# A change to a kernel

A Trainium2 kernel in Tile for eight cores. Each change is traced through the code before it is run; then its result is given, and at the end why.

## The inputs

From the reference program:

~~~python
D_MODEL = 1024
BATCH = 1
SEQ = 2048
DEPTH = 1
GRID_W = 64
N_HEADS = 8
N_KV_HEADS = 2
HEAD_DIM = 64
GQA_GROUP = N_HEADS // N_KV_HEADS
ATTN_WIDTH = N_HEADS * HEAD_DIM
KV_WIDTH = N_KV_HEADS * HEAD_DIM
LRU_WIDTH = D_MODEL - ATTN_WIDTH
LRU_BLOCKS = 8
LRU_BLOCK = LRU_WIDTH // LRU_BLOCKS
LRU_C = 8.0
LRU_CONV_W = 4
D_FF = 3 * D_MODEL
FFN_CONV_W = 3
Q_BLOCK = 128
ROPE_THETA = 10000.0
EPS = 1e-6
IN_WIDTH = ATTN_WIDTH + 2 * KV_WIDTH + 2 * LRU_WIDTH
kernel_name = "hymba_attn_rglru_convffn_encoder"
_drawn_inputs = setup_float32
def setup_float32(seed: int = 0) -> dict:
    key = jax.random.key(0)
    ks = jax.random.split(key, 32)
    f32 = jnp.float32
    def nrm(k, shape, scale):
        return jax.random.normal(k, shape, f32) * scale
    def gain(k, shape):
        return 1.0 + 0.02 * jax.random.normal(k, shape, f32)
    def lam_init(k):
        u = jax.random.uniform(k, (DEPTH, LRU_WIDTH), f32, 0.9, 0.999)
        a = u ** (1.0 / LRU_C)
        return jnp.log(a) - jnp.log1p(-a)
    L = DEPTH
    return {
        "x": jax.random.normal(ks[0], (BATCH, SEQ, D_MODEL), f32),
        "norm1_g": gain(ks[1], (L, D_MODEL)),
        "w_in": nrm(ks[2], (L, D_MODEL, IN_WIDTH), D_MODEL ** -0.5),
        "q_norm_g": gain(ks[3], (L, HEAD_DIM)),
        "k_norm_g": gain(ks[4], (L, HEAD_DIM)),
        "lru_conv_w": nrm(ks[5], (L, LRU_CONV_W, LRU_WIDTH), LRU_CONV_W ** -0.5),
        "lru_conv_b": nrm(ks[6], (L, LRU_WIDTH), 0.01),
        "wa_f": nrm(ks[7], (L, LRU_BLOCKS, LRU_BLOCK, LRU_BLOCK), LRU_BLOCK ** -0.5),
        "ba_f": nrm(ks[8], (L, LRU_BLOCKS, LRU_BLOCK), 0.01),
        "wx_f": nrm(ks[9], (L, LRU_BLOCKS, LRU_BLOCK, LRU_BLOCK), LRU_BLOCK ** -0.5),
        "bx_f": nrm(ks[10], (L, LRU_BLOCKS, LRU_BLOCK), 0.01),
        "lam_f": lam_init(ks[11]),
        "wa_b": nrm(ks[12], (L, LRU_BLOCKS, LRU_BLOCK, LRU_BLOCK), LRU_BLOCK ** -0.5),
        "ba_b": nrm(ks[13], (L, LRU_BLOCKS, LRU_BLOCK), 0.01),
        "wx_b": nrm(ks[14], (L, LRU_BLOCKS, LRU_BLOCK, LRU_BLOCK), LRU_BLOCK ** -0.5),
        "bx_b": nrm(ks[15], (L, LRU_BLOCKS, LRU_BLOCK), 0.01),
        "lam_b": lam_init(ks[16]),
        "w_out": nrm(ks[17], (L, D_MODEL, D_MODEL), D_MODEL ** -0.5),
        "norm2_g": gain(ks[18], (L, D_MODEL)),
        "w_up": nrm(ks[19], (L, D_MODEL, 2 * D_FF), D_MODEL ** -0.5),
        "up_conv_w": nrm(ks[20], (L, FFN_CONV_W, 2 * D_FF), FFN_CONV_W ** -0.5),
        "up_conv_b": nrm(ks[21], (L, 2 * D_FF), 0.01),
        "w_down": nrm(ks[22], (L, D_FF, D_MODEL), D_FF ** -0.5),
        "final_g": gain(ks[23], (D_MODEL,)),
    }
def setup_float32(seed=0):
    import zlib
    import numpy as np
    out = dict(_drawn_inputs(seed))
    spreads = {}
    factors = {'norm1_g': 4.126,
     'q_norm_g': 8.0,
     'k_norm_g': 8.0,
     'ba_f': 43.027,
     'bx_f': 40.27,
     'ba_b': 47.772,
     'bx_b': 43.629,
     'norm2_g': 11.763,
     'up_conv_b': 22.38,
     'final_g': 8.447}
    for name, (base, spread) in spreads.items():
        noise = np.random.default_rng([zlib.crc32(name.encode()), seed]).standard_normal(out[name].shape)
        drawn = base * np.exp(spread * noise) if base else spread * noise
        out[name] = __import__('jax').numpy.asarray(drawn.astype(out[name].dtype))
    for name, factor in factors.items():
        out[name] = (out[name] * factor).astype(out[name].dtype)
    return out
def setup_inputs():
    return {k: jnp.asarray(v).astype(jnp.bfloat16) for k, v in setup_float32(0).items()}
~~~

## The kernel

This version passes the check below. Parts that the changes do not touch are left out, as marked.

~~~python
import numpy as np
import concourse.bass as bass
import concourse.tile as tile
from concourse import mybir
from concourse.libnrt import PhysicalAddress, logical_to_physical_core_id
from concourse.masks import make_identity
from concourse.replica_groups import get_dma_mask_from_physical
F32, BF = mybir.dt.float32, mybir.dt.bfloat16
ACT = mybir.ActivationFunctionType
ALU = mybir.AluOpType
AX = mybir.AxisListType
EPS = 1e-6
GROUPS = [list(range(8))]
# ... lines 14 to 23 left out
def _rope_tables():
# ... lines 25 to 27 left out
    for half, pos in enumerate((t // 64, t % 64)):
        ang = pos.astype(np.float32)[:, None] * inv[None, :].astype(np.float32)
        o = half * 32
        cos[:, o:o + 16] = cos[:, o + 16:o + 32] = np.cos(ang)
        sin[:, o:o + 16], sin[:, o + 16:o + 32] = -np.sin(ang), np.sin(ang)
    return np.concatenate([cos, sin], axis=1)
# ... lines 34 to 38 left out
class _Peer:
    def __init__(self, arm, rank):
        base = arm.logical - arm.logical % 8
        phys = logical_to_physical_core_id(base + rank, arm.node_id_4)
# ... lines 43 to 59 stand in the diff
        p = _Peer(arm, 0)
        cc.remote_dma_fused([bass.RemoteDMATransfer(
            dma_engine_mask=p.mask, srcs=[src],
            dsts=[bass.Dst(dst_of(me), rid=p.rid, pnc=p.pnc, write_sem=sem.sem)])])
        if me == 0:
            base = arm.logical
            n = 0
            for r in range(8):
                phys = logical_to_physical_core_id(base + r, arm.node_id_4)
                n += bin(get_dma_mask_from_physical(phys, int(arm) % 128)).count("1")
            cc.wait_inc(sem, n, acquire=acquire)
def kernel(tc, ins, outs):
    nc = tc.nc
    out = outs[0]
    pid = nc.sync.partition_id()
    gpid = nc.gpsimd.partition_id()
    rope_c = nc.inline_tensor(_rope_tables(), name="rope_tab")
    mask_c = nc.inline_tensor(_halo_mask(), name="halo_mask")
    x2d, w_in2, w_out2 = ins["x"][0], ins["w_in"][0], ins["w_out"][0]
    w_up2, w_down2 = ins["w_up"][0], ins["w_down"][0]
    from contextlib import ExitStack
    with ExitStack() as st:
# ... lines 82 to 93 stand in the diff
        fgb = wts.tile([128, 1024], BF, name="fgb")
        mixT = wts.tile([128, 2050], BF, name="mixT")
        rcv2 = [wts.tile([128, 8, 130], BF, name=f"rcv2_{h}") for h in range(2)]
        w_up_sb, w_dn = [], []
        def chunk(j):
            pool = st.enter_context(tc.tile_pool(name=f"chunk{j}", bufs=1, reuse_waits="tile"))
            w_up_sb.append(pool.tile([128, 2, 8, 768], BF, name=f"w_up{j}"))
            w_dn.append(pool.tile([128, 6, 1024], BF, name=f"w_dn{j}"))
        def load_chunk(j):
            for e in range(2):
                c0 = j * 768 + e * 3072
                nc.sync.dma_start(out=w_up_sb[j][:, e], in_=w_up2[:, c0:c0 + 768].rearrange("(k p) c -> p k c", p=128))
            nc.sync.dma_start(out=w_dn[j][:], in_=w_down2[j * 768:j * 768 + 768].rearrange("(i p) d -> p i d", p=128))
# ... lines 107 to 134 stand in the diff
        crow = const.tile([96, 2, 128], BF, name="crow")
        lpr = const.tile([128, 4], BF, name="lp")
        wd = const.tile([64, 4], BF, name="wd")
        mask = const.tile([128, 4], F32, name="mask")
        bda = const.tile([128, 128], BF, name="bda")
        bdx = const.tile([128, 128], BF, name="bdx")
        nc.vector.memset(bda[:], 0.0)
        nc.vector.memset(bdx[:], 0.0)
# ... lines 143 to 150 stand in the diff
            nc.gpsimd.dma_start(out=lpr[pr, 2:3], in_=ins["lam_" + t][0:1, :].rearrange("o p -> p o"))
            nc.gpsimd.dma_start(out=lpr[pr, 0:1], in_=ins["ba_" + t][0].rearrange("o p -> p o"))
            nc.gpsimd.dma_start(out=lpr[pr, 1:2], in_=ins["bx_" + t][0].rearrange("o p -> p o"))
            nc.gpsimd.dma_start(out=lpr[pr, 3:4], in_=ins["lru_conv_b"][0:1, :].rearrange("o p -> p o"))
# ... lines 155 to 161 stand in the diff
        nc.vector.memset(mhalf[:], -0.5)
# ... lines 163 to 171 stand in the diff
        nc.vector.tensor_copy(wdf[:], wd[:])
        la = const.tile([128, 4], F32, name="la")
        nc.scalar.activation(la[:, 0:1], lpf[:, 2:3], ACT.Abs)
        nc.scalar.activation(la[:, 1:2], la[:, 0:1], ACT.Exp, scale=-1.0)
        nc.scalar.activation(la[:, 2:3], la[:, 1:2], ACT.Ln, bias=1.0)
        nc.vector.scalar_tensor_tensor(la[:, 3:4], lpf[:, 2:3], 0.0, la[:, 2:3], op0=ALU.min, op1=ALU.subtract)
        cl = const.tile([128, 4], F32, name="cl")
        nc.vector.tensor_scalar(cl[:, 0:1], la[:, 3:4], 4.0, None, op0=ALU.mult)
        nc.vector.tensor_scalar(cl[:, 1:2], la[:, 3:4], 8.0, None, op0=ALU.mult)
        nc.vector.tensor_scalar(cl[:, 2:4], lpf[:, 0:2], 0.5, None, op0=ALU.mult)
        lnh = const.tile([128, 1], F32, name="lnh")
        nc.vector.memset(lnh[:], float(np.log(0.5)))
        dg = const.tile([64, 4, 128], BF, name="dg")
        for j in range(4):
            for h in range(2):
                nc.vector.tensor_scalar(dg[:, j, h * 64:h * 64 + 64], ident[0:64, 0:64], wdf[:, j:j + 1], None, op0=ALU.mult)
        sel = const.tile([128, 2, 128], BF, name="sel")
# ... lines 189 to 292 stand in the diff
        gate(crow[0:1, 0, 0:1])
        for j in range(4):
            src = ins["up_conv_w"][0, j] if j < 3 else ins["up_conv_b"][0]
            nc.sync.dma_start(out=crow[(j % 2) * 48:(j % 2) * 48 + 48, j // 2], in_=src.rearrange("(k p) -> k p", p=128))
        gate(w_out_sb[0:1, 0, 0:1])
        gate(w_out_sb[64:65, 0, 0:1])
        for h in range(2):
            nc.sync.dma_start(out=w_out_sb[h * 64:h * 64 + 64], in_=w_out2[h * 512:h * 512 + 512].rearrange("(r p) d -> p r d", p=64))
        for h in range(2):
            gate(xres[0:1, h, 0:1])
            nc.sync.dma_start(out=xres[:, h], in_=x2d[bass.ds(pid * 128 + h * 1024, 128), :])
# ... lines 304 to 312 left out
        for h in range(2):
            base = gpid * 128 + h * 1024
            for e, row in enumerate(((base + 2047) % 2048, (base + 128) % 2048)):
# ... lines 316 to 329 stand in the diff
        R = lpool.tile([128, 2048], F32, name="R")
# ... lines 331 to 454 stand in the diff
        def misc(shape, dt=F32):
            return pmp.tile(list(shape), dt, name="misc")
        pg2 = misc([128, 8], BF)
        nc.tensor.transpose(pg2[:], grow2[:], ident[0:8, 0:8])
        nc.vector.tensor_copy(gT[:, 8:16], pg2[:])
        cT = const.tile([128, 2, 96], F32, name="cT")
        for j in range(2):
            pc = misc([128, 96], BF)
            nc.tensor.transpose(pc[:], crow[:, j], ident[0:96, 0:96])
            nc.vector.tensor_copy(cT[:, j], pc[:])
        xhalo = const.tile([128, 2, 2, 8], BF, name="xhalo")
        pxh = misc([128, 32], BF)
        nc.tensor.transpose(pxh[:], xhrow[:], ident[0:32, 0:32])
        nc.vector.tensor_copy(xhalo[:].rearrange("p h e k -> p (h e k)"), pxh[:])
        ff = st.enter_context(tc.tile_pool(name="ff", bufs=1, side="right"))
        ff3 = st.enter_context(tc.tile_pool(name="ff3", bufs=4, side="right"))
# ... lines 471 to 473 left out
        def inv_rms(src, junk, tag):
            ss = ff.tile([128, 1], F32, name=tag)
            nc.scalar.activation(junk, src, ACT.Square, accum_out=ss[:])
            nc.gpsimd.tensor_scalar(ss[:], ss[:], 1.0 / 1024, EPS, op0=ALU.mult, op1=ALU.add)
            nc.gpsimd.tensor_tensor(ss[:], ss[:], mhalf[:, 0:1], op=ALU.pow)
            return ss
        def project(h):
            rc = rcv2[h]
            for n in range(2):
                px = misc([128, 512])
                for r in range(8):
                    nc.tensor.matmul(px[:], rc[:, r, 1:129], w_out_sb[:, r, n * 512:n * 512 + 512], start=(r == 0), stop=(r == 7))
                nc.vector.tensor_tensor(x1[h][:, n * 512:n * 512 + 512], px[:], xres[:, h, n * 512:n * 512 + 512], op=ALU.add)
            ss = inv_rms(x1[h][:], fin[h][:], f"ssx{h}")
            pha = misc([128, 8, 2])
            for d in range(8):
                for r in range(8):
                    nc.tensor.matmul(pha[:, d], w_out_sb[:, r, d * 128:d * 128 + 128], rc[:, r, 0:130:129], start=(r == 0), stop=(r == 7))
            xh = ff.tile([128, 2, 8], F32, name=f"xh{h}")
            nc.vector.tensor_tensor(xh[:], pha[:].rearrange("p d e -> p e d"), xhalo[:, h], op=ALU.add)
            sqh = ff.tile([128, 16], F32, name=f"sqh{h}")
            nc.vector.tensor_tensor(sqh[:], xh[:].rearrange("p e d -> p (e d)"), xh[:].rearrange("p e d -> p (e d)"), op=ALU.mult)
            psh = misc([128, 16])
            nc.tensor.matmul(psh[:], ones_f[:], sqh[:], start=True, stop=True)
            rh = ff.tile([128, 2], F32, name=f"rh{h}")
            nc.vector.tensor_reduce(rh[:], psh[:].rearrange("p (e d) -> p e d", e=2), axis=AX.X, op=ALU.add)
            nc.gpsimd.tensor_scalar(rh[:], rh[:], 1.0 / 1024, EPS, op0=ALU.mult, op1=ALU.add)
            nc.gpsimd.tensor_tensor(rh[:], rh[:], mhalf[:], op=ALU.pow)
            nc.vector.tensor_scalar(fin[h][:], x1[h][:], ss[:], None, op0=ALU.mult)
            pt = misc([128, 8, 128], BF)
            for k in range(8):
                nc.tensor.transpose(pt[:, k], fin[h][:, k * 128:k * 128 + 128], ident[:])
            nc.vector.tensor_tensor(h2T[h][:, :, 1:129], pt[:], gT[:, 8:16, None].to_broadcast([128, 8, 128]), op=ALU.mult)
            nc.vector.tensor_tensor(rh[:], rh[:], mask[:, h * 2:h * 2 + 2], op=ALU.mult)
            for e in range(2):
                nc.vector.scalar_tensor_tensor(h2T[h][:, :, e * 129], xh[:, e], rh[:, e:e + 1], gT[:, 8:16], op0=ALU.mult, op1=ALU.mult)
        def ffn(h, hooks):
            pd = pdp.tile([128, 1024], F32, name="pd")
            live = {}
            def up(i):
                pu = pup.tile([128, 2, 256], F32, name="pu")
                us = []
                for e in range(2):
                    for k in range(8):
                        nc.tensor.matmul(pu[:, e, 0:130], w_up_sb[i // 6][:, e, k, (i % 6) * 128:(i % 6) * 128 + 128], h2T[h][:, k], start=(k == 0), stop=(k == 7))
                    us.append(pu[:, e, 0:130])
                ys = []
                for e in range(2):
                    f = e * 24 + i
                    u = us[e]
                    y = ff3.tile([128, 128], F32, name=f"y{e}", bufs=3)
                    nc.scalar.activation(y[:], u[:, 1:129], ACT.Identity, scale=cT[:, 0, 48 + f:49 + f], bias=cT[:, 1, 48 + f:49 + f])
                    ys.append(y)
                for e in range(2):
                    f = e * 24 + i
                    u, y = us[e], ys[e]
                    nc.vector.scalar_tensor_tensor(y[:], u[:, 0:128], cT[:, 0, f:f + 1], y[:], op0=ALU.mult, op1=ALU.add)
                    yb = ff3.tile([128, 128], BF, name=f"yb{e}")
                    nc.vector.scalar_tensor_tensor(yb[:], u[:, 2:130], cT[:, 1, f:f + 1], y[:], op0=ALU.mult, op1=ALU.add)
                    live[i, e] = yb
            def act(i):
                gg = ff3.tile([128, 128], BF, name="gg")
                nc.scalar.activation(gg[:], live[i, 0][:], ACT.Gelu_apprx_tanh)
                gm = ff3.tile([128, 128], BF, name="gm")
                nc.vector.tensor_tensor(gm[:], gg[:], live[i, 1][:], op=ALU.mult)
# ... lines 539 to 554 left out
            nc.vector.tensor_tensor(x2[:], pd[:], x1[h][:], op=ALU.add)
            ss = inv_rms(x2[:], fin[h][:], f"ssf{h}")
            nc.vector.scalar_tensor_tensor(fin[h][:], x2[:], ss[:], fgb[:], op0=ALU.mult, op1=ALU.mult)
        def gather(h, gat):
# ... lines 559 to 568 stand in the diff
~~~

## The check

Each version is built for the chip and then run in the instruction-level simulator with its race detector on. The run must end, and the outputs must be finite and agree with the reference within bounds. A version can fail by a data race, a semaphore race, a deadlock, NaN or inf, wrong values, a read of memory that it has not written, or a refusal by the build. The simulator fills memory that was never written with NaN and refuses most reads of bytes that still belong to an earlier tile. Tile gives a tile its slot at its first write; tiles of one tag take their slots in the order in which the code first writes them, while other ready work may be reordered; a deadlock over slots is found when the kernel is built.

## Change 1, to the kernel above

~~~diff
--- before.py
+++ after.py
@@ -43,17 +43,32 @@
         pa = PhysicalAddress.from_phys(phys, node_id=arm.node_id_4)
         self.rank, self.rid, self.pnc = rank, pa.rid, pa.pnc
         self.mask = get_dma_mask_from_physical(int(arm) % 128, phys)
-def _engine_masks(peers, per):
-    free, got = 0xFFFF, {}
-    for p in sorted(peers, key=lambda p: bin(p.mask).count("1")):
-        m = 0
-        for e in range(16):
-            if (free & p.mask) >> e & 1 and bin(m).count("1") < per:
-                m |= 1 << e
-        assert bin(m).count("1") == per, (hex(p.mask), hex(free))
-        free &= ~m
-        got[p.rank] = m
-    return got
+def _engine_masks(peers):
+    for per in (4, 2, 1):
+        free, got = 0xFFFF, {}
+        for p in sorted(peers, key=lambda p: bin(p.mask).count("1")):
+            m = 0
+            for e in range(16):
+                if (free & p.mask) >> e & 1 and bin(m).count("1") < per:
+                    m |= 1 << e
+            free &= ~m
+            got[p.rank] = m
+        if all(bin(m).count("1") == per for m in got.values()):
+            return got, per
+    raise AssertionError("no engines")
+def _exchange(tc, cc, sem, group_of, src_of, dst_of, acquire):
+    for arm in tc.SwitchCoreId([mybir.EngineType.Pool], n=256):
+        me = arm.logical % 8
+        ranks = group_of(me)
+        peers = [_Peer(arm, r) for r in ranks]
+        masks, per = _engine_masks(peers)
+        cc.remote_dma_fused([
+            bass.RemoteDMATransfer(
+                dma_engine_mask=masks[p.rank],
+                pieces=[([src], [bass.Dst(dst, rid=p.rid, pnc=p.pnc, write_sem=sem.sem)])
+                        for src, dst in zip(src_of(k), dst_of(ranks.index(me)))])
+            for k, p in enumerate(peers)])
+        cc.wait_inc(sem, per * len(ranks), acquire=acquire)
 def _gather_to_0(tc, cc, sem, src, dst_of, acquire):
     for arm in tc.SwitchCoreId([mybir.EngineType.Pool], n=256):
         me = arm.logical % 8
@@ -82,12 +97,20 @@
         const = st.enter_context(tc.tile_pool(name="const", bufs=1))
         wts = st.enter_context(tc.tile_pool(name="wts", bufs=1))
         pst = ExitStack()
-        psum = pst.enter_context(tc.tile_pool(name="psum", bufs=3, space=bass.MemoryType.PSUM))
-        psmall = pst.enter_context(tc.tile_pool(name="psmall", bufs=2, space=bass.MemoryType.PSUM))
-        def big(dt=F32, shape=(128, 1024)):
-            return psum.tile(list(shape), dt, name="big")
-        def small(shape, dt=F32):
-            return psmall.tile(list(shape), dt, name="small")
+        P = bass.MemoryType.PSUM
+        mxp = pst.enter_context(tc.tile_pool(name="mxp", bufs=2, space=P))
+        exq = pst.enter_context(tc.tile_pool(name="exq", bufs=3, space=P))
+        smp = pst.enter_context(tc.tile_pool(name="smp", bufs=1, space=P))
+        smt = smp.tile([128, 4, 128], F32, name="smt")
+        sm_next = [0]
+        def mx():
+            return mxp.tile([128, 1024], F32, name="mx")
+        def ex(dt=F32):
+            return exq.tile([128, 512 if dt == F32 else 1024], dt, name="ex")
+        def sm(shape):
+            i = sm_next[0] % 4
+            sm_next[0] += 1
+            return smt[0:shape[0], i, 0:shape[1]]
         w_out_sb = wts.tile([128, 8, 1024], BF, name="w_out_sb")
         xres = wts.tile([128, 2, 1024], BF, name="xres")
         xhrow = wts.tile([32, 128], BF, name="xhrow")
@@ -107,28 +130,28 @@
         chunk(0)
         attx = ExitStack()
         att = attx.enter_context(tc.tile_pool(name="att", bufs=1, side="right"))
-        rcvq = att.tile([128, 8, 640], BF, name="rcvq")
-        rcvl = att.tile([128, 8, 256], BF, name="rcvl")
+        rcvq = att.tile([128, 4, 1280], BF, name="rcvq")
+        rcvl = att.tile([128, 4, 512], BF, name="rcvl")
         qaug = att.tile([65, 2048], BF, name="qaug")
         kaug = att.tile([65, 2048], BF, name="kaug")
         vaug = att.tile([128, 16, 65], BF, name="vaug")
         mcol = att.tile([128, 16], BF, name="mcol")
         ap2 = attx.enter_context(tc.tile_pool(name="ap2", bufs=2, side="right"))
-        ptp = attx.enter_context(tc.tile_pool(name="ptp", bufs=12, side="right"))
+        ptp = attx.enter_context(tc.tile_pool(name="ptp", bufs=24, side="right"))
         ph1 = ExitStack()
         p1 = ph1.enter_context(tc.tile_pool(name="p1", bufs=1, side="right"))
-        x_sb = p1.tile([128, 2, 1024], BF, name="x_sb")
-        wq_sb = p1.tile([128, 8, 768], BF, name="wq_sb")
-        wl_sb = p1.tile([128, 8, 1024], BF, name="wl_sb")
-        for a in range(2):
-            nc.sync.dma_start(out=x_sb[:, a], in_=x2d[bass.ds(pid * 256 + a * 128, 128), :])
-        def load_in(dst, c0, c1):
-            for hf in range(2):
-                nc.sync.dma_start(out=dst[:, hf * 4:hf * 4 + 4], in_=w_in2[hf * 512:hf * 512 + 512, c0:c1].rearrange("(k p) c -> p k c", p=128))
+        x_sb = p1.tile([128, 4, 1024], BF, name="x_sb")
+        wq_sb = p1.tile([128, 8, 384], BF, name="wq_sb")
+        wl_sb = p1.tile([128, 8, 512], BF, name="wl_sb")
+        r0 = pid % 4 * 512
+        for a in range(4):
+            nc.sync.dma_start(out=x_sb[:, a], in_=x2d[bass.ds(r0 + a * 128, 128), :])
+        def load_in(dst, c0, n, src):
+            nc.sync.dma_start(out=dst[:, :, c0:c0 + n], in_=w_in2[:, bass.ds(src, n)].rearrange("(k p) c -> p k c", p=128))
         nc.scalar.preload_act_table_set("natural_log_exp_and_others")
         ident = const.tile([128, 128], BF, name="ident")
         make_identity(nc, ident[:])
-        rope = p1.tile([128, 2, 128], F32, name="rope")
+        rope = p1.tile([128, 4, 128], F32, name="rope")
         g2 = p1.tile([128, 2, 64], BF, name="g2")
         grow = const.tile([8, 128], BF, name="grow")
         grow2 = const.tile([8, 128], BF, name="grow2")
@@ -143,8 +166,10 @@
         nc.scalar.dma_start(out=grow[:], in_=ins["norm1_g"][0].rearrange("(k p) -> k p", p=128))
         nc.scalar.dma_start(out=g2[:, 0], in_=ins["q_norm_g"][0:1, :].partition_broadcast(128))
         nc.scalar.dma_start(out=g2[:, 1], in_=ins["k_norm_g"][0:1, :].partition_broadcast(128))
-        nc.sync.dma_start(out=rope[:], in_=rope_c[bass.ds(pid * 256, 256), :].rearrange("(a p) d -> p a d", p=128))
-        load_in(wq_sb, 0, 768)
+        nc.sync.dma_start(out=rope[:], in_=rope_c[bass.ds(r0, 512), :].rearrange("(a p) d -> p a d", p=128))
+        load_in(wq_sb, 0, 256, pid // 4 * 256)
+        load_in(wq_sb, 256, 64, 512 + pid // 4 * 64)
+        load_in(wq_sb, 320, 64, 640 + pid // 4 * 64)
         nc.sync.dma_start(out=grow2[:], in_=ins["norm2_g"][0].rearrange("(k p) -> k p", p=128))
         for h, t in enumerate("fb"):
             pr = slice(h * 64, h * 64 + 64)
@@ -155,7 +180,8 @@
             nc.sync.dma_start(out=bda[pr, pr], in_=ins["wa_" + t][0, 0])
             nc.sync.dma_start(out=bdx[pr, pr], in_=ins["wx_" + t][0, 0])
         nc.sync.dma_start(out=wd[:], in_=ins["lru_conv_w"][0].rearrange("j p -> p j"))
-        load_in(wl_sb, 768, 1792)
+        load_in(wl_sb, 0, 256, 768 + pid // 4 * 256)
+        load_in(wl_sb, 256, 256, 1280 + pid // 4 * 256)
         eps_t = const.tile([128, 1], F32, name="eps_t")
         nc.vector.memset(eps_t[:], EPS)
         mhalf = const.tile([128, 2], F32, name="mhalf")
@@ -163,9 +189,9 @@
         ones_f = const.tile([128, 128], F32, name="ones_f")
         nc.vector.memset(ones_f[:], 1.0)
         gT = const.tile([128, 16], F32, name="gT")
-        pg = small([128, 8], BF)
-        nc.tensor.transpose(pg[:], grow[0:8], ident[0:8, 0:8])
-        nc.vector.tensor_copy(gT[:, 0:8], pg[:])
+        pg = sm([128, 8])
+        nc.tensor.matmul(pg, grow[:], ident[0:8, 0:8], start=True, stop=True)
+        nc.vector.tensor_copy(gT[:, 0:8], pg)
         lpf = const.tile([128, 4], F32, name="lpf")
         nc.vector.tensor_copy(lpf[:], lpr[:])
         wdf = const.tile([64, 4], F32, name="wdf")
@@ -189,104 +215,94 @@
         nc.vector.memset(sel[:], 0.0)
         nc.vector.tensor_copy(sel[0:64, 0, 64:128], ident[0:64, 0:64])
         nc.vector.tensor_copy(sel[64:128, 1, 64:128], ident[64:128, 64:128])
-        CS = p1.tile([128, 2, 2, 640], F32, name="CS")
-        CSs = p1.tile([128, 2, 2, 2, 64], F32, name="CSs")
+        CSs = p1.tile([128, 4, 2, 2, 64], F32, name="CSs")
+        CS = p1.tile([128, 4, 2, 320], F32, name="CS")
         for w in range(2):
             sc = (0.125, 1.0)[w]
-            nc.vector.scalar_tensor_tensor(CSs[:, :, 0, w], rope[:, :, 0:64], sc, g2[:, w, None].to_broadcast([128, 2, 64]).rearrange("p a d -> p a d"), op0=ALU.mult, op1=ALU.mult)
-            for a in range(2):
+            nc.vector.scalar_tensor_tensor(CSs[:, :, 0, w], rope[:, :, 0:64], sc, g2[:, w, None].to_broadcast([128, 4, 64]), op0=ALU.mult, op1=ALU.mult)
+            for a in range(4):
                 for e in range(2):
                     nc.vector.scalar_tensor_tensor(
                         CSs[:, a, 1, w].rearrange("p (u v i) -> p u v i", u=2, v=2)[:, :, e],
                         rope[:, a, 64:128].rearrange("p (u v i) -> p u v i", u=2, v=2)[:, :, e], sc,
                         g2[:, w].rearrange("p (u v i) -> p u v i", u=2, v=2)[:, :, 1 - e], op0=ALU.mult, op1=ALU.mult)
-        for a in range(2):
+        for a in range(4):
             for c in range(2):
-                for w, (h0, h1) in enumerate(((0, 8), (8, 10))):
-                    nc.gpsimd.tensor_copy(CS[:, a, c, h0 * 64:h1 * 64].rearrange("p (h d) -> p h d", d=64), CSs[:, a, c, w, None].to_broadcast([128, h1 - h0, 64]))
-        ss1 = p1.tile([128, 2], F32, name="ss1")
-        rs1 = p1.tile([128, 2], F32, name="rs1")
-        h_sb = p1.tile([128, 2, 1024], BF, name="h_sb")
-        hT = p1.tile([128, 8, 256], BF, name="hT")
-        for a in range(2):
-            nc.scalar.activation(h_sb[:, a], x_sb[:, a], ACT.Square, accum_out=ss1[:, a:a + 1])
+                nc.gpsimd.tensor_copy(CS[:, a, c, 0:256].rearrange("p (h d) -> p h d", d=64), CSs[:, a, c, 0, None].to_broadcast([128, 4, 64]))
+                nc.gpsimd.tensor_copy(CS[:, a, c, 256:320], CSs[:, a, c, 1])
+        ss1 = p1.tile([128, 4], F32, name="ss1")
+        rs1 = p1.tile([128, 4], F32, name="rs1")
+        h_sb = p1.tile([128, 4, 1024], BF, name="h_sb")
+        hT = p1.tile([128, 8, 512], BF, name="hT")
+        for a in range(4):
+            if a % 2:
+                nc.vector.scalar_tensor_tensor(h_sb[:, a], x_sb[:, a], 1.0, x_sb[:, a], op0=ALU.mult, op1=ALU.mult, accum_out=ss1[:, a:a + 1])
+            else:
+                nc.scalar.activation(h_sb[:, a], x_sb[:, a], ACT.Square, accum_out=ss1[:, a:a + 1])
+        for a in range(4):
             nc.scalar.activation(rs1[:, a:a + 1], ss1[:, a:a + 1], ACT.Ln, scale=1.0 / 1024, bias=eps_t[:])
             nc.scalar.activation(rs1[:, a:a + 1], rs1[:, a:a + 1], ACT.Exp, scale=-0.5)
             nc.vector.tensor_scalar(h_sb[:, a], x_sb[:, a], rs1[:, a:a + 1], None, op0=ALU.mult)
-        for a in range(2):
-            pT = small((128, 8, 128), BF)
-            for k in range(8):
-                nc.tensor.transpose(pT[:, k], h_sb[:, a, k * 128:k * 128 + 128], ident[:])
-            nc.vector.tensor_tensor(hT[:, :, a * 128:a * 128 + 128], pT[:], gT[:, 0:8, None].to_broadcast([128, 8, 128]), op=ALU.mult)
-        sndq = p1.tile([128, 8, 256], BF, name="sndq")
-        sndkv = p1.tile([128, 2, 384], BF, name="sndkv")
-        sndl = p1.tile([128, 8, 256], BF, name="sndl")
-        t1 = p1.tile([128, 2, 640], F32, name="t1")
-        t2 = p1.tile([128, 2, 640], F32, name="t2")
-        sq = p1.tile([128, 2, 640], F32, name="sq")
-        ssh = p1.tile([128, 20], F32, name="ssh")
-        qk = p1.tile([128, 2, 10, 2, 64], BF, name="qk")
-        pzs = []
-        for a in range(2):
-            pz = big()
-            pzs.append(pz)
-            for (c0, c1) in ((0, 512), (512, 768)):
+        for kp in range(4):
+            pT = ex(BF)
+            for e in range(2):
+                k = kp * 2 + e
+                for a in range(4):
+                    nc.tensor.transpose(pT[:, e * 512 + a * 128:e * 512 + a * 128 + 128], h_sb[:, a, k * 128:k * 128 + 128], ident[:])
+            nc.scalar.activation(hT[:, kp * 2], pT[:, 0:512], ACT.Copy, scale=gT[:, kp * 2:kp * 2 + 1])
+            nc.vector.tensor_scalar(hT[:, kp * 2 + 1], pT[:, 512:1024], gT[:, kp * 2 + 1:kp * 2 + 2], None, op0=ALU.mult)
+        sndq = p1.tile([128, 4, 512], BF, name="sndq")
+        sndkv = p1.tile([128, 768], BF, name="sndkv")
+        sndl = p1.tile([128, 4, 512], BF, name="sndl")
+        t1 = p1.tile([128, 4, 320], F32, name="t1")
+        t2 = p1.tile([128, 4, 320], F32, name="t2")
+        sq = p1.tile([128, 4, 320], F32, name="sq")
+        ssh = p1.tile([128, 4, 5], F32, name="ssh")
+        qk = p1.tile([128, 4, 5, 2, 64], BF, name="qk")
+        for ap in range(2):
+            pz = mx()
+            for a in (ap * 2, ap * 2 + 1):
+                z = pz[:, a % 2 * 512:a % 2 * 512 + 384]
                 for k in range(8):
-                    nc.tensor.matmul(pz[:, c0:c1], hT[:, k, a * 128:a * 128 + 128], wq_sb[:, k, c0:c1], start=(k == 0), stop=(k == 7))
-            nc.scalar.activation(sq[:, a], pz[:, 0:640], ACT.Square)
-            nc.scalar.copy(sndkv[:, :, 256 + a * 64:320 + a * 64], pz[:, 640:768].rearrange("p (g d) -> p g d", g=2))
-            nc.vector.tensor_tensor(t1[:, a], pz[:, 0:640], CS[:, a, 0], op=ALU.mult)
-            nc.vector.tensor_tensor(t2[:, a].rearrange("p (h v i) -> p h v i", v=2, i=16),
-                                    pz[:, 0:640].rearrange("p (h v i) -> p h v i", v=2, i=16)[:, :, ::-1],
-                                    CS[:, a, 1].rearrange("p (h v i) -> p h v i", v=2, i=16), op=ALU.mult)
-        nc.vector.tensor_reduce(ssh[:], sq[:].rearrange("p a (h d) -> p (a h) d", d=64), axis=AX.X, op=ALU.add)
-        nc.scalar.activation(ssh[:], ssh[:], ACT.Ln, scale=1.0 / 64, bias=eps_t[:])
-        nc.scalar.activation(ssh[:], ssh[:], ACT.Exp, scale=-0.5)
-        for a in range(2):
-            nc.vector.tensor_tensor(t1[:, a], t1[:, a], t2[:, a], op=ALU.add)
-            nc.vector.tensor_tensor(qk[:, a, :, 0], t1[:, a].rearrange("p (h d) -> p h d", d=64),
-                                    ssh[:, a * 10:a * 10 + 10, None].to_broadcast([128, 10, 64]), op=ALU.mult)
-            nc.gpsimd.tensor_copy(qk[:, a, :, 1], qk[:, a, :, 0])
-        for v in range(2):
-            for j2 in range(2):
-                px = big(F32, (128, 2, 256))
-                for j in range(2):
-                    c0 = v * 512 + (j2 * 2 + j) * 128
-                    for k in range(8):
-                        nc.tensor.matmul(px[:, j], wl_sb[:, k, c0:c0 + 128], hT[:, k], start=(k == 0), stop=(k == 7))
-                for o in range(2):
-                    dst = sndl[v * 64:v * 64 + 64].rearrange("p (j o) f -> p j o f", o=2)[:, j2 * 2:j2 * 2 + 2, o]
-                    nc.scalar.copy(dst, px[o * 64:o * 64 + 64])
-        def exchange(src_pieces, dst_of, sem, cc, acquire):
-            for arm in tc.SwitchCoreId([mybir.EngineType.Pool], n=256):
-                me = arm.logical % 8
-                peers = [_Peer(arm, r) for r in range(8)]
-                masks = _engine_masks(peers, 2)
-                cc.remote_dma_fused([
-                    bass.RemoteDMATransfer(
-                        dma_engine_mask=masks[p.rank],
-                        pieces=[([src], [bass.Dst(dst, rid=p.rid, pnc=p.pnc, write_sem=sem.sem)])
-                                for src, dst in zip(src_pieces(p.rank), dst_of(me))])
-                    for p in peers])
-            cc.wait_inc(sem, 16, acquire=acquire)
+                    nc.tensor.matmul(z, hT[:, k, a * 128:a * 128 + 128], wq_sb[:, k], start=(k == 0), stop=(k == 7))
+                nc.scalar.activation(sq[:, a], z[:, 0:320], ACT.Square)
+                nc.scalar.copy(sndkv[:, 512 + a * 64:576 + a * 64], z[:, 320:384])
+                nc.vector.tensor_tensor(t1[:, a], z[:, 0:320], CS[:, a, 0], op=ALU.mult)
+                nc.vector.tensor_tensor(t2[:, a].rearrange("p (h v i) -> p h v i", v=2, i=16),
+                                        z[:, 0:320].rearrange("p (h v i) -> p h v i", v=2, i=16)[:, :, ::-1],
+                                        CS[:, a, 1].rearrange("p (h v i) -> p h v i", v=2, i=16), op=ALU.mult)
+                nc.gpsimd.tensor_tensor(t1[:, a], t1[:, a], t2[:, a], op=ALU.add)
+            sl = slice(ap * 2, ap * 2 + 2)
+            nc.vector.tensor_reduce(ssh[:, sl].rearrange("p a h -> p (a h)"), sq[:, sl].rearrange("p a (h d) -> p (a h) d", d=64), axis=AX.X, op=ALU.add)
+            nc.scalar.activation(ssh[:, sl], ssh[:, sl], ACT.Ln, scale=1.0 / 64, bias=eps_t[:])
+            nc.scalar.activation(ssh[:, sl], ssh[:, sl], ACT.Exp, scale=-0.5)
+            for a in (ap * 2, ap * 2 + 1):
+                nc.vector.tensor_tensor(qk[:, a, :, 0], t1[:, a].rearrange("p (h d) -> p h d", d=64),
+                                        ssh[:, a, :, None].to_broadcast([128, 5, 64]), op=ALU.mult)
+                nc.gpsimd.tensor_copy(qk[:, a, :, 1], qk[:, a, :, 0])
         nc.gpsimd.memset(mixT[:, 0:1], 0.0)
         nc.gpsimd.memset(mixT[:, 2049:2050], 0.0)
         nc.gpsimd.memset(kaug[64:65, :], 1.0)
         nc.gpsimd.memset(vaug[:, :, 64:65], 1.0)
-        with tc.collective(replica_groups=GROUPS, shared_outs=[rcvl[:], rcvq[:]], sems=2) as cc:
-            exchange(lambda r: [sndl[:, r]], lambda me: [rcvl[:, me]], cc.sems[0], cc, [rcvl[:]])
-            pqs = [small((128, 4, 256), BF) for _ in range(2)]
-            for c in range(8):
-                for a in range(2):
-                    nc.tensor.transpose(pqs[c // 4][:, c % 4, a * 128:a * 128 + 128], qk[:, a, c].rearrange("p e d -> p (e d)"), ident[:])
-                if c % 4 == 3:
-                    nc.vector.tensor_copy(sndq[:, c - 3:c + 1], pqs[c // 4][:])
-            pk = small((128, 2, 256), BF)
-            for g in range(2):
-                for a in range(2):
-                    nc.tensor.transpose(pk[:, g, a * 128:a * 128 + 128], qk[:, a, 8 + g].rearrange("p e d -> p (e d)"), ident[:])
-            nc.vector.tensor_copy(sndkv[:, :, 0:256], pk[:])
-            exchange(lambda r: [sndq[:, r], sndkv[:, r // 4]], lambda me: [rcvq[:, me, 0:256], rcvq[:, me, 256:640]], cc.sems[1], cc, [rcvq[:]])
+        def half(me):
+            return [me // 4 * 4 + k for k in range(4)]
+        def xryr(v):
+            for j in range(2):
+                px = ex()
+                for k in range(8):
+                    nc.tensor.matmul(px[:], wl_sb[:, k, v * 256 + j * 128:v * 256 + j * 128 + 128], hT[:, k], start=(k == 0), stop=(k == 7))
+                for o in range(2):
+                    nc.scalar.copy(sndl[v * 64:v * 64 + 64, j * 2 + o], px[o * 64:o * 64 + 64])
+        with tc.collective(replica_groups=GROUPS, shared_outs=[rcvl[:], rcvq[:]], sems=2, stream="in") as cc:
+            for c in (4, 0, 1, 2, 3):
+                pq = ex(BF)
+                for a in range(4):
+                    nc.tensor.transpose(pq[:, a * 128:a * 128 + 128], qk[:, a, c].rearrange("p e d -> p (e d)"), ident[:])
+                nc.vector.tensor_copy(sndkv[:, 0:512] if c == 4 else sndq[:, c], pq[:, 0:512])
+            _exchange(tc, cc, cc.sems[0], half, lambda k: [sndq[:, k], sndkv[:]], lambda j: [rcvq[:, j, 0:512], rcvq[:, j, 512:1280]], [rcvq[:]])
+            xryr(0)
+            xryr(1)
+            _exchange(tc, cc, cc.sems[1], half, lambda k: [sndl[:, k]], lambda j: [rcvl[:, j]], [rcvl[:]])
         ph1.close()
         def gate(dst):
             nc.gpsimd.tensor_copy(dst, rcvq[0:1, 0, 0:1])
@@ -316,14 +332,13 @@
                 nc.gpsimd.dma_start(out=xhrow[(h * 2 + e) * 8:(h * 2 + e) * 8 + 8], in_=x2d[bass.ds(row, 1), :].rearrange("o (k p) -> (o k) p", p=128))
         nc.gpsimd.dma_start(out=mask[:], in_=mask_c[bass.ds(gpid, 1), :].partition_broadcast(128))
         nc.gpsimd.dma_start(out=fgb[:], in_=ins["final_g"][None, :].partition_broadcast(128))
+        ET = mybir.EngineType
+        ms = ExitStack()
+        ms.enter_context(tc.manual_schedule(engines={ET.PE, ET.Activation, ET.DVE}))
         lr = ExitStack()
         lpool = lr.enter_context(tc.tile_pool(name="lru", bufs=1, side="right"))
         xrp = lpool.tile([64, 2052], BF, name="xrp")
-        nc.vector.memset(xrp[:, 0:2], 0.0)
-        nc.vector.memset(xrp[:, 2050:2052], 0.0)
-        nc.vector.tensor_copy(xrp[:, 2:2050].rearrange("p (r t) -> p r t", r=8), rcvl[0:64])
         gy = lpool.tile([128, 2048], BF, name="gy")
-        nc.scalar.activation(gy[64:128], rcvl[64:128].rearrange("p r t -> p (r t)"), ACT.Gelu_apprx_tanh)
         xc = lpool.tile([128, 2048], BF, name="xc")
         xc_rev = xc[64:128, ::-1]
         Aa = lpool.tile([128, 2048], F32, name="A")
@@ -331,124 +346,166 @@
         U = lpool.tile([128, 2048], F32, name="U")
         I_ = lpool.tile([128, 2048], BF, name="I_")
         H = lpool.tile([128, 2048], BF, name="H")
-        for hh in range(2):
-            pc = big()
+        Hb = H[:, ::-1]
+        nc.gpsimd.memset(xrp[:, 0:2], 0.0)
+        nc.gpsimd.memset(xrp[:, 2050:2052], 0.0)
+        nc.gpsimd.tensor_copy(xrp[:, 2:2050].rearrange("p (r t) -> p r t", r=4), rcvl[0:64])
+        def hs(hh):
+            return slice(hh * 1024, hh * 1024 + 1024)
+        def lru_gelu():
+            nc.scalar.activation(gy[64:128], rcvl[64:128].rearrange("p r t -> p (r t)"), ACT.Gelu_apprx_tanh)
+        def lru_conv(hh):
+            pc = mx()
             for n in range(2):
                 t0 = hh * 1024 + n * 512
                 for j in range(4):
                     nc.tensor.matmul(pc[:, n * 512:n * 512 + 512], dg[:, j], xrp[:, t0 + j:t0 + j + 512], start=(j == 0), stop=(j == 3))
-            nc.vector.tensor_scalar(xc[0:64, hh * 1024:hh * 1024 + 1024], pc[0:64], lpf[0:64, 3:4], None, op0=ALU.add)
-            nc.scalar.activation(xc_rev[:, hh * 1024:hh * 1024 + 1024], pc[64:128], ACT.Identity, bias=lpf[64:128, 3:4])
-        for hh in range(2):
-            hs = slice(hh * 1024, hh * 1024 + 1024)
+            nc.vector.tensor_scalar(xc[0:64, hs(hh)], pc[0:64], lpf[0:64, 3:4], None, op0=ALU.add)
+            nc.scalar.activation(xc_rev[:, hs(hh)], pc[64:128], ACT.Identity, bias=lpf[64:128, 3:4])
+        def lru_gate(hh):
             for w, (dst, b) in enumerate(((R, 2), (I_, 3))):
-                pr = big()
+                pr = mx()
                 for n in range(2):
                     t0 = hh * 1024 + n * 512
                     nc.tensor.matmul(pr[:, n * 512:n * 512 + 512], (bda, bdx)[w][:], xc[:, t0:t0 + 512], start=True, stop=True)
-                nc.scalar.activation(dst[:, hs], pr[:], ACT.Tanh, scale=0.5, bias=cl[:, b:b + 1])
-        nc.vector.tensor_copy(qaug[0:64].rearrange("p (r t) -> p r t", r=8), rcvq[0:64, :, 0:256])
-        nc.vector.tensor_copy(kaug[0:64].rearrange("p (r t) -> p r t", r=8), rcvq[0:64, :, 256:512])
-        nc.gpsimd.tensor_copy(vaug[:, :, 0:64].rearrange("p (r a) d -> p r a d", a=2), rcvq[:, :, 512:640].rearrange("p r (a d) -> p r a d", a=2))
-        def max_pass(q0, nq):
-            for qt in range(q0, q0 + nq):
-                m2 = ap2.tile([128, 2], F32, name="m2")
-                for hh in range(2):
-                    ps = big()
-                    for n in range(2):
-                        rp = slice(n * 64, n * 64 + 64)
-                        r0 = hh * 4 + n * 2
-                        nc.tensor.matmul(ps[:, n * 512:n * 512 + 512],
-                                         rcvq[rp, qt // 2, (qt % 2) * 128:(qt % 2) * 128 + 128],
-                                         rcvq[rp, r0:r0 + 2, 256:512], start=True, stop=True)
-                    nc.vector.tensor_reduce(m2[:, hh:hh + 1], ps[:], axis=AX.X, op=ALU.max)
-                nc.vector.tensor_reduce(mcol[:, qt:qt + 1], m2[:], axis=AX.X, op=ALU.max, negate=True)
-            pm = small([1, 512], BF)
-            for q in range(nq):
-                nc.tensor.transpose(pm[:, q * 128:q * 128 + 128], mcol[:, q0 + q:q0 + q + 1], ident[:])
-            nc.vector.tensor_copy(qaug[64:65, q0 * 128:(q0 + nq) * 128], pm[:, 0:nq * 128])
-        def exp_pass(q0, nq):
-            w = nq * 128
-            per = 512 // w
-            PT = []
-            for k0 in range(0, 16, 2 * per):
-                ps = big()
-                for n in range(2):
-                    for i in range(per):
-                        kt = k0 + n * per + i
-                        nc.tensor.matmul(ps[:, n * 512 + i * w:n * 512 + i * w + w], kaug[:, kt * 128:kt * 128 + 128],
-                                         qaug[:, q0 * 128:q0 * 128 + w], start=True, stop=True)
-                pt = ptp.tile([128, 2, 512], BF, name="PT")
-                nc.scalar.activation(pt[:, :, 0:per * w], ps[:].rearrange("p (a q) -> p a q", a=2)[:, :, 0:per * w], ACT.Exp)
-                PT.append(pt)
-            def get(kt, q):
-                o = (kt % per) * w + q * 128
-                return PT[kt // (2 * per)][:, (kt // per) % 2, o:o + 128]
-            return get
-        def av_pass(q0, nq, get):
-            for q in range(nq):
-                po = small([128, 65])
-                for kt in range(16):
-                    nc.tensor.matmul(po[:], get(kt, q), vaug[:, kt], start=(kt == 0), stop=(kt == 15))
-                rc = ap2.tile([128, 1], F32, name="rc")
-                nc.vector.reciprocal(rc[:], po[:, 64:65])
-                ao = ap2.tile([128, 64], BF, name="ao")
-                nc.vector.tensor_scalar(ao[:], po[:, 0:64], rc[:], None, op0=ALU.mult)
-                pt = small([64, 128], BF)
-                nc.tensor.transpose(pt[:], ao[:], ident[:])
-                t0 = 1 + (q0 + q) * 128
-                nc.vector.tensor_copy(mixT[0:64, t0:t0 + 128], pt[:])
-        blocks = [(0, 4), (4, 4), (8, 1), (9, 4), (13, 3)]
-        max_pass(*blocks[0])
-        tc.keep_in_program_order(nc.scalar.preload_act_table_set("natural_log_exp_and_others"))
-        nc.scalar.activation(Aa[:], R[:], ACT.Exp, scale=cl[:, 0:1], bias=cl[:, 0:1])
-        nc.scalar.activation(R[:], R[:], ACT.Exp, scale=cl[:, 1:2], bias=cl[:, 1:2])
-        nc.vector.tensor_scalar(I_[:], I_[:], 1.0, None, op0=ALU.add)
-        nc.gpsimd.tensor_tensor(U[:], I_[:], xc[:], op=ALU.mult)
-        nc.vector.tensor_scalar(R[:], R[:], 1.0 - 2.0 ** -23, None, op0=ALU.min)
-        nc.scalar.activation(R[:], R[:], ACT.Ln, scale=-1.0, bias=1.0)
-        nc.scalar.activation(R[:], R[:], ACT.Exp, scale=0.5, bias=lnh[:])
-        nc.gpsimd.memset(R[:, 0:1], 0.5)
-        nc.gpsimd.tensor_tensor(U[:], U[:], R[:], op=ALU.mult)
-        g0 = exp_pass(*blocks[0])
-        max_pass(*blocks[1])
-        nc.vector.tensor_tensor_scan(H[:], Aa[:], U[:], 0.0, op0=ALU.mult, op1=ALU.add)
-        av_pass(*blocks[0], g0)
-        g1 = exp_pass(*blocks[1])
-        Hb = H[:, ::-1]
-        for hh in range(2):
-            ph = big()
+                nc.scalar.activation(dst[:, hs(hh)], pr[:], ACT.Tanh, scale=0.5, bias=cl[:, b:b + 1])
+        def lru_a(hh):
+            nc.scalar.activation(R[:, hs(hh)], R[:, hs(hh)], ACT.Exp, scale=cl[:, 1:2], bias=cl[:, 1:2])
+            nc.vector.tensor_scalar(R[:, hs(hh)], R[:, hs(hh)], 1.0 - 2.0 ** -23, None, op0=ALU.min)
+            nc.vector.tensor_scalar(I_[:, hs(hh)], I_[:, hs(hh)], 1.0, None, op0=ALU.add)
+            nc.gpsimd.tensor_tensor(U[:, hs(hh)], I_[:, hs(hh)], xc[:, hs(hh)], op=ALU.mult)
+        def lru_a0(hh):
+            nc.scalar.activation(Aa[:, hs(hh)], R[:, hs(hh)], ACT.Exp, scale=cl[:, 0:1], bias=cl[:, 0:1])
+        def lru_mult(hh):
+            nc.scalar.activation(R[:, hs(hh)], R[:, hs(hh)], ACT.Ln, scale=-1.0, bias=1.0)
+            nc.scalar.activation(R[:, hs(hh)], R[:, hs(hh)], ACT.Exp, scale=0.5, bias=lnh[:])
+            if hh == 0:
+                nc.gpsimd.memset(R[:, 0:1], 0.5)
+            nc.gpsimd.tensor_tensor(U[:, hs(hh)], U[:, hs(hh)], R[:, hs(hh)], op=ALU.mult)
+        def lru_scan(hh):
+            nc.vector.tensor_tensor_scan(H[:, hs(hh)], Aa[:, hs(hh)], U[:, hs(hh)], H[:, 1023:1024] if hh else 0.0, op0=ALU.mult, op1=ALU.add)
+        def lru_out(hh):
+            ph = mx()
             for n in range(2):
                 t0 = hh * 1024 + n * 512
                 nc.tensor.matmul(ph[:, n * 512:n * 512 + 512], sel[:, 0], H[:, t0:t0 + 512], start=True, stop=False)
                 nc.tensor.matmul(ph[:, n * 512:n * 512 + 512], sel[:, 1], Hb[:, t0:t0 + 512], start=False, stop=True)
-            nc.vector.tensor_tensor(mixT[64:128, 1 + hh * 1024:1025 + hh * 1024], ph[64:128], gy[64:128, hh * 1024:hh * 1024 + 1024], op=ALU.mult)
+            nc.vector.tensor_tensor(mixT[64:128, 1 + hh * 1024:1025 + hh * 1024], ph[64:128], gy[64:128, hs(hh)], op=ALU.mult)
+        nc.gpsimd.tensor_copy(vaug[:, :, 0:64].rearrange("p (r a) d -> p r a d", a=4), rcvq[:, :, 1024:1280].rearrange("p r (a d) -> p r a d", a=4))
+        def augment():
+            nc.vector.tensor_copy(qaug[0:64].rearrange("p (r t) -> p r t", r=4), rcvq[0:64, :, 0:512])
+            nc.vector.tensor_copy(kaug[0:64].rearrange("p (r t) -> p r t", r=4), rcvq[0:64, :, 512:1024])
+        def max_tile(qt):
+            m2 = ap2.tile([128, 2], F32, name="m2")
+            for hh in range(2):
+                ps = mx()
+                for n in range(2):
+                    rp = slice(n * 64, n * 64 + 64)
+                    nc.tensor.matmul(ps[:, n * 512:n * 512 + 512], rcvq[rp, qt // 4, qt % 4 * 128:qt % 4 * 128 + 128],
+                                     rcvq[rp, hh * 2 + n, 512:1024], start=True, stop=True)
+                nc.vector.tensor_reduce(m2[:, hh:hh + 1], ps[:], axis=AX.X, op=ALU.max)
+            nc.vector.tensor_reduce(mcol[:, qt:qt + 1], m2[:], axis=AX.X, op=ALU.max, negate=True)
+        def max_row(qt):
+            pm = sm([1, 128])
+            nc.tensor.matmul(pm, mcol[:, qt:qt + 1], ident[:], start=True, stop=True)
+            nc.vector.tensor_copy(qaug[64:65, qt * 128:qt * 128 + 128], pm)
+        PTs = {}
+        def exp_part(b, lo, hi):
+            q0, nq = blocks[b]
+            w = nq * 128
+            per = 512 // w
+            for k0 in range(lo, hi, per):
+                ps = ex()
+                for i in range(per):
+                    kt = k0 + i
+                    nc.tensor.matmul(ps[:, i * w:i * w + w], kaug[:, kt * 128:kt * 128 + 128], qaug[:, q0 * 128:q0 * 128 + w], start=True, stop=True)
+                pt = ptp.tile([128, 512], BF, name="PT")
+                nc.scalar.activation(pt[:, 0:per * w], ps[:, 0:per * w], ACT.Exp)
+                for i in range(per):
+                    PTs[b, k0 + i] = (pt, i * w)
+        def av_tile(b, q):
+            q0, nq = blocks[b]
+            po = sm([128, 65])
+            for kt in range(16):
+                pt, o = PTs[b, kt]
+                nc.tensor.matmul(po, pt[:, o + q * 128:o + q * 128 + 128], vaug[:, kt], start=(kt == 0), stop=(kt == 15))
+            rc = ap2.tile([128, 1], F32, name="rc")
+            nc.vector.reciprocal(rc[:], po[:, 64:65])
+            ao = ap2.tile([128, 64], BF, name="ao")
+            nc.vector.tensor_scalar(ao[:], po[:, 0:64], rc[:], None, op0=ALU.mult)
+            return ao
+        def av_out(b, q, ao):
+            pt = sm([64, 128])
+            nc.tensor.matmul(pt, ao[:], ident[:], start=True, stop=True)
+            t0 = 1 + (blocks[b][0] + q) * 128
+            nc.scalar.copy(mixT[0:64, t0:t0 + 128], pt)
+        def av(b, qs):
+            for q in qs:
+                av_out(b, q, av_tile(b, q))
+        blocks = [(0, 2), (2, 4), (6, 3), (9, 4), (13, 3)]
+        def mix_exchange(h, cc):
+            _exchange(tc, cc, cc.sems[h], lambda me: list(range(8)),
+                      lambda r: [mixT[:, h * 1024 + r * 128:h * 1024 + r * 128 + 130]], lambda j: [rcv2[h][:, j]], [rcv2[h][:]])
+        def M(*qts):
+            for qt in qts:
+                max_tile(qt)
+                if qt:
+                    max_row(qt - 1)
+        M(0, 1, 2)
+        augment()
+        exp_part(0, 0, 8)
+        M(3)
+        exp_part(0, 8, 16)
+        M(4)
+        lru_gelu()
+        lru_conv(0)
+        lru_conv(1)
+        M(5)
+        lru_gate(0)
+        M(6)
+        lru_gate(1)
+        nc.scalar.preload_act_table_set("natural_log_exp_and_others")
+        lru_a0(0)
+        lru_a(0)
+        lru_a0(1)
+        lru_a(1)
+        exp_part(1, 0, 4)
+        M(7)
+        av(0, (0, 1))
+        lru_mult(0)
+        lru_mult(1)
+        exp_part(1, 4, 10)
+        M(8)
+        exp_part(1, 10, 16)
+        M(9)
+        lru_scan(0)
+        exp_part(2, 0, 8)
+        lru_scan(1)
+        av(1, (0, 1, 2, 3))
+        exp_part(2, 8, 16)
+        lru_out(0)
+        lru_out(1)
+        M(10)
+        av(2, (0, 1, 2))
+        with tc.collective(replica_groups=GROUPS, shared_outs=[r[:] for r in rcv2], sems=2) as cc:
+            mix_exchange(0, cc)
+            M(11, 12, 13)
+            exp_part(3, 0, 8)
+            M(14)
+            exp_part(3, 8, 16)
+            M(15)
+            max_row(15)
+            av(3, (0, 1, 2, 3))
+            exp_part(4, 0, 16)
+            av(4, (0, 1, 2))
+            mix_exchange(1, cc)
         lr.close()
         chunk(2)
         load_chunk(2)
-        max_pass(*blocks[2])
-        g2 = exp_pass(*blocks[2])
-        av_pass(*blocks[1], g1)
-        max_pass(*blocks[3])
-        av_pass(*blocks[2], g2)
-        g3 = exp_pass(*blocks[3])
-        max_pass(*blocks[4])
-        def mix_exchange(h, cc):
-            def sl(r):
-                t0 = h * 1024 + r * 128
-                return [mixT[:, t0:t0 + 130]]
-            exchange(sl, lambda me: [rcv2[h][:, me]], cc.sems[h], cc, [rcv2[h][:]])
-        with tc.collective(replica_groups=GROUPS, shared_outs=[r[:] for r in rcv2], sems=2) as cc:
-            mix_exchange(0, cc)
-            av_pass(*blocks[3], g3)
-            g4 = exp_pass(*blocks[4])
-            av_pass(*blocks[4], g4)
-            mix_exchange(1, cc)
         attx.close()
         pst.close()
         chunk(3)
         load_chunk(3)
-        P = bass.MemoryType.PSUM
         pdp = st.enter_context(tc.tile_pool(name="pdp", bufs=1, space=P, reuse_waits="tile"))
         pup = st.enter_context(tc.tile_pool(name="pup", bufs=4, space=P, reuse_waits="tile"))
         pmp = st.enter_context(tc.tile_pool(name="pmp", bufs=2, space=P, reuse_waits="tile"))
@@ -559,10 +616,9 @@
             with tc.collective(replica_groups=GROUPS, shared_outs=[gat], sems=1, stream=f"gather{h}") as cc:
                 _gather_to_0(tc, cc, cc.sems[0], fin[h][:], lambda me: gat[:, me], [gat])
             nc.sync.dma_start(out=out[0, h * 1024:h * 1024 + 1024, :].rearrange("(r p) d -> p r d", p=128), in_=gat)
-        ET = mybir.EngineType
-        with tc.manual_schedule(engines={ET.PE, ET.Activation, ET.DVE}):
-            project(0)
-            ffn(0, {12: lambda: project(1)})
-            gather(0, w_out_sb[:])
-            ffn(1, {})
+        project(0)
+        ffn(0, {12: lambda: project(1)})
+        gather(0, w_out_sb[:])
+        ffn(1, {})
+        ms.close()
         gather(1, w_up_sb[0][:].rearrange("p e k c -> p (e k c)")[:, 0:8192].rearrange("p (r d) -> p r d", r=8))
~~~

### Trace

1. The diff, hunk by hunk.
 - `_engine_masks` tries 4, 2 and 1 engines per peer. `_exchange` sends to a group and waits `per * len(ranks)` inside each core arm.
 - PSUM pools become `mxp`, `exq` and one `smt` tile shared by `sm()`.
 - `rcvq`, `rcvl`, `x_sb`, `wq_sb`, `wl_sb` and `rope` change to 512 tokens and half the columns per core.
 - `pg` becomes a matmul.
 - Phase 1 (norm, projection, rope, transposes) is rewritten, with two exchanges in halves of four cores.
 - The LRU and attention become small functions, issued in a hand order under `manual_schedule` on PE, Activation and DVE.
 - The tail closes `ms` after `ffn(1, {})`.

2. PSUM space. `mx` is [128,1024] F32, two banks, times 2 = 4. `ex` is 512 F32 or 1024 BF, one bank, times 3 = 3. `smt` is 4*128*4 = 2048 bytes, one bank. The total is 8 of 8. Later, `pdp` 2, `pup` 4 and `pmp` 2 are allocated after `pst.close()`.

3. SBUF space. `rcvq` stays 10240 bytes, `rcvl` 4096, and `ptp` 24*1024 equals the old 12*2048. In `p1`: x_sb +4096, wq -6144, wl -8192, rope +1024, CSs +2048, h_sb +4096, hT +4096; CS, t1, t2, sq, qk and the sends are unchanged. Growth is 1 KiB, which is small.

4. Do the input columns match the split? For `pid` 5, `pid // 4` is 1: q comes from 256 to 511, k from 576 to 639, v from 704 to 767, xr from 1024 to 1279, yr from 1536 to 1791. The reference orders the widths 512, 128, 128, 512, 512, so these are heads 4 to 7, KV head 1 and LRU blocks 4 to 7. Tokens are `pid % 4 * 512` = 512 to 1023. The `rope` rows use the same `r0`. The layout agrees.

5. Do the sends land where they are read? Rank 5 is index 1 in `half`; peer k gets `sndq[:, k]` (512) and `sndkv[:]` (768) at `rcvq[:, 1, 0:512]` and `[512:1280]`. `sndkv` holds k in 0:512 and v at `512 + a * 64`. Readers take k at 512:1024 and v at 1024:1280 with `a=4`, so vaug tile r*4+a is the right key tile. `sndl[v * 64.., j * 2 + o]` holds block j*2+o, sent to core k of the half. All pieces are written before the exchange: c = 4, 0, 1, 2, 3 fill `sndkv` and `sndq`, and both `xryr` calls fill `sndl`.

6. Does the wait count match the increments? With eight peers, 4 each would need 32 of 16 engines, so `per` is 2, which the old assertion already held on every core; 2*8 = 16 as before. With four peers, `per` is 4 if the greedy pick finds four disjoint engines for each, giving 16. A receiver uses its own `per`, while its increments come from the senders' `per`. Could cores disagree? That depends on `get_dma_mask_from_physical`, whose result is not printed. If all four cores of a half choose alike, the count is exact. Nothing printed shows a disagreement, so this remains a residual risk rather than a finding. Each exchange has its own semaphore.

7. Phase 1 operands. `pT` holds two k chunks of 512 BF in one bank. ACT reads the first half and DVE the second; the Trainium skill (PSUM page) makes such a pair a collision. Tile's bank tracking serializes two engines on one bank of one tensor, and `pT` is one tile. The same closes `pz`, where ACT reads `z` for `sq` and DVE for `t1`. `nc.gpsimd.tensor_tensor(t1...)` has SBUF operands only.

8. `smt` is written by PE in one slot while DVE or ACT may read another, all in one bank. It is one tile, so the same tracking orders them. Does `start=True` of one slot destroy another group? `po` runs its 16 matmuls contiguously, and the clear touches bits, not data. `max_row` and `av_out` are single matmuls against `ident`, so a BF value comes through exactly.

9. Are the negated maxima ready for each block? `M(0, 1, 2)` issues rows 0 and 1; block 0 needs 0 to 1. Block 1 needs 2 to 5; `M(6)` issues row 5 earlier. Block 2 needs 6 to 8; `M(9)` gives 8. Block 3 needs 9 to 12; `M(11, 12, 13)` gives 12. Block 4 needs 13 to 15; `M(14)`, `M(15)` and `max_row(15)` precede it. `augment()` fills rows 0 to 63 before the first `exp_part`.

10. Can the 24 `PT` slots deadlock in program order? Block 0 takes 8 (per = 2). Block 1 takes 4, then `av(0)` frees 8, then 12 more: 24 allocated. `exp_part(2, 0, 8)` reuses the 8 freed. `av(1)` frees 16 before `exp_part(2, 8, 16)`. Block 3 follows `av(2)` with 16, and block 4 follows `av(3)`. No allocation waits on a later instruction of the same order. `mx`, `ex`, `m2`, `rc` and `ao` are consumed before their slots come round.

11. LRU order. `xc_rev` for half 1 fills backward columns 0 to 1023, and both `lru_conv` calls precede `lru_gate(0)`. `lru_a0` reads `R` before `lru_a` overwrites it, in both halves. The scan for half 1 starts from `H[:, 1023:1024]`, a BF [P,1] operand: the Trainium skill (VectorE page) allows a scalar at its own dtype. It also says same-engine read-after-write needs a semaphore; Tile tracks this overlap on `H`. Rounding the carry to BF costs one rounding, comparable to H itself. `lru_out(0)` reads reversed `H` from half 1, and both scans come earlier.

12. Mix sends. Half 0 reads mixT columns 0 to 1025; blocks 0 to 2 write 1 to 1152, `lru_out` writes rows 64 to 127, and column 0 is memset. Half 1 reads 1024 to 2049 after `av(4)`. Pool's wait for half 0 blocks nothing PE, ACT or DVE need before half 1, and every core issues the exchanges in the same order, so no cycle forms.

13. Removed names: `big`, `small` and `exchange` have no printed use left; `P` is now defined earlier. Lines 304 to 312 are left out.

14. Weighing: no certain fault was found. The riskiest new access is the four-peer exchange into `rcvq`, closed by `cc.wait_inc(sem, per * len(ranks), acquire=acquire)` provided `per` is uniform; next are the shared `smt` bank and the BF scan carry, closed in steps 8 and 11. The forecast is a pass, with a hang from unequal `per` as the main alternative.

Verdict before the run: it passes the check (chance of passing: 72 in 100).

### Result

The version passed the check.

## Why change 1 passed

A near version deadlocked:

~~~text
concourse.bass_interp.DeadlockException: Deadlock detected!
Tile PT_1971 (needed by I-1972, InstActivation from kernel.py::423) is waiting for a slot of tag 'PT' (without tag= or offset=, a tile's tag is its name) of pool 'ptp' (bufs=24); all of that tag's slots are held by PT_1742, PT_1746, PT_1750, PT_1754, PT_1821, PT_1825, PT_1829, PT_1833, PT_1837, PT_1841, PT_1857, PT_1861, PT_1865, PT_1869, PT_1873, PT_1877, PT_1894, PT_1898, PT_1902, PT_1906, PT_1910, PT_1914, PT_1918, PT_1922.
[cut]
~~~

From that version to this one:

~~~diff
--- before.py
+++ after.py
@@ -294,5 +294,5 @@
                 for o in range(2):
                     nc.scalar.copy(sndl[v * 64:v * 64 + 64, j * 2 + o], px[o * 64:o * 64 + 64])
-        with tc.collective(replica_groups=GROUPS, shared_outs=[rcvl[:], rcvq[:]], sems=2) as cc:
+        with tc.collective(replica_groups=GROUPS, shared_outs=[rcvl[:], rcvq[:]], sems=2, stream="in") as cc:
             for c in (4, 0, 1, 2, 3):
                 pq = ex(BF)
@@ -482,8 +482,7 @@
         exp_part(2, 0, 8)
         lru_scan(1)
-        av(1, (0, 1))
+        av(1, (0, 1, 2, 3))
         exp_part(2, 8, 16)
         lru_out(0)
-        av(1, (2, 3))
         lru_out(1)
         M(10)
~~~

The order could most easily have broken at the `PT` slots. The pool has `bufs=24`, and under `manual_schedule` PE and Activation keep program order. Block 1 is `(2, 4)`, so `per` is 1 and its exponentials take 16 tiles. Each holds one key tile for all four query tiles, and `av_tile` loops over all 16 key tiles, so every tile stays live until the last query tile has been read. `exp_part(2, 0, 8)` takes 8 more: 16 + 8 = 24.

In this version `av(1, (0, 1, 2, 3))` stands before `exp_part(2, 8, 16)`. It ends every read of block 1, and 16 slots come free.

The near version had only `av(1, (0, 1))` there and put `av(1, (2, 3))` after `exp_part(2, 8, 16)`. The message lists 24 holders: groups of 4, 6 and 6, matching `exp_part(1, 0, 4)`, `(1, 4, 10)` and `(1, 10, 16)`, then 8 matching `exp_part(2, 0, 8)`. Tiles of one tag are first written in code order, so `PT_1971` is the first tile of `exp_part(2, 8, 16)`. Its slot needed readers that stood later in the fixed order. A slot is freed only after its tile's last reader. The added `stream="in"` plays no part in this message.

The trace in hindsight. Step 10 decided it: its 8, 4, 12, 8 and 16 recount correctly, and "`av(1)` frees 16 before `exp_part(2, 8, 16)`" is exactly the line the near version lacked.

Step 12 is false in "Pool's wait for half 0 blocks nothing": there is no Pool wait, because `cc.wait_inc` by default executes nothing and holds later accesses to the `acquire` buffers. The word "waits" in step 1 has the same fault: inside the core arm the call only announces the count.

Step 6 rested on engine masks that are not printed. The pass settles, for the simulator, that the counts are met; nothing was run on a chip. Step 14 ranked that exchange as the riskiest access and did not name the `PT` slots, the place that the near version shows to be tight.

To carry over. When a hand-ordered schedule splits the consumers of a block around the next block's producers, count the slots still held by tiles whose last reader comes later in that order.
